# A change to a kernel

A Trainium2 kernel in Tile. Each change is traced through the code before it is run; then its result is given, and at the end why.

## The inputs

From the reference program:

~~~python
D_MODEL = 1024
BATCH = 1
SEQ = 512
DEPTH = 1
CTX_LEN = 256
GRID_W = 64
GLA_HEADS = 4
GLA_DK = 128
GLA_DV = 256
GLA_RANK = 16
GLA_TAU = 16.0
GLA_CHUNK = 64
GLA_QK = GLA_HEADS * GLA_DK
GLA_V = GLA_HEADS * GLA_DV
RET_HEADS = 4
RET_DK = 128
RET_DV = 256
RET_CHUNK = 128
RET_QK = RET_HEADS * RET_DK
RET_V = RET_HEADS * RET_DV
ROPE_BASE = 10000.0
N_GROUPS = 4
EXPERTS_PER_GROUP = 8
N_EXPERTS = N_GROUPS * EXPERTS_PER_GROUP
TOP_K = 2
EXPERT_FF = 256
MOE_BLOCK = 128
NORM_EPS = 1e-6
IN_SPLITS = (GLA_QK, GLA_QK, GLA_V, GLA_V, GLA_RANK, GLA_RANK,
             RET_QK, RET_QK, RET_V, RET_V, D_MODEL, D_MODEL)
IN_WIDTH = sum(IN_SPLITS)
kernel_name = 'hybrid_gla_retention_hmoe_dit_block'
_drawn_inputs = setup_inputs
def setup_inputs(seed: int = 0) -> dict:
    key = jax.random.key(seed)
    ks = jax.random.split(key, 24)
    def nrm(k, shape, scale):
        return jax.random.normal(k, shape, jnp.float32) * scale
    D = D_MODEL
    return {
        'x': nrm(ks[0], (BATCH, SEQ, D), 1.0),
        'c': nrm(ks[1], (BATCH, D), 1.0),
        'ctx': nrm(ks[2], (BATCH, CTX_LEN, D), 1.0),
        'c_ctx': nrm(ks[3], (D,), 1.0),
        'w_ada': nrm(ks[4], (DEPTH, D, 6 * D), D ** -0.5),
        'b_ada': nrm(ks[5], (DEPTH, 6 * D), 0.02),
        'norm_mix': 1.0 + nrm(ks[6], (DEPTH, D), 0.05),
        'norm_ffn': 1.0 + nrm(ks[7], (DEPTH, D), 0.05),
        'w_in': nrm(ks[8], (DEPTH, D, IN_WIDTH), D ** -0.5),
        'gla_lr_w': nrm(ks[9], (DEPTH, 2, GLA_RANK, GLA_QK), GLA_RANK ** -0.5),
        'gla_lr_b': nrm(ks[10], (DEPTH, 2, GLA_QK), 0.1),
        'gla_norm': 1.0 + nrm(ks[11], (DEPTH, GLA_DV), 0.05),
        'w_branch_gla': nrm(ks[12], (DEPTH, GLA_V, D), GLA_V ** -0.5),
        'w_branch_ret': nrm(ks[13], (DEPTH, RET_V, D), RET_V ** -0.5),
        'w_out': nrm(ks[14], (DEPTH, D, D), D ** -0.5),
        'w_router_group': nrm(ks[15], (DEPTH, D, N_GROUPS), D ** -0.5),
        'b_router_group': nrm(ks[16], (DEPTH, N_GROUPS), 0.01),
        'w_router_expert': nrm(ks[17], (DEPTH, D, N_EXPERTS), D ** -0.5),
        'b_router_expert': nrm(ks[18], (DEPTH, N_EXPERTS), 0.01),
        'w_expert_gate': nrm(ks[19], (DEPTH, N_EXPERTS, D, EXPERT_FF), D ** -0.5),
        'w_expert_up': nrm(ks[20], (DEPTH, N_EXPERTS, D, EXPERT_FF), D ** -0.5),
        'w_expert_down': nrm(ks[21], (DEPTH, N_EXPERTS, EXPERT_FF, D), EXPERT_FF ** -0.5),
        'norm_final': 1.0 + nrm(ks[22], (D,), 0.05),
    }
def setup_inputs(seed=0):
    import zlib
    import numpy as np
    out = dict(_drawn_inputs(seed))
    spreads = {}
    factors = {'b_router_group': 5.789, 'b_router_expert': 2.854, 'gla_lr_b': 2.741}
    for name, (base, spread) in spreads.items():
        noise = np.random.default_rng([zlib.crc32(name.encode()), seed]).standard_normal(out[name].shape)
        drawn = base * np.exp(spread * noise) if base else spread * noise
        out[name] = __import__('jax').numpy.asarray(drawn.astype(out[name].dtype))
    for name, factor in factors.items():
        out[name] = (out[name] * factor).astype(out[name].dtype)
    return out
~~~

## The kernel

This version passes the check below. Parts that the changes do not touch are left out, as marked.

~~~python
import math
from contextlib import ExitStack, nullcontext
from functools import partial
import numpy as np
import concourse.bass as bass
import concourse.tile as tile
from concourse import mybir
from concourse._compat import with_exitstack
F32 = mybir.dt.float32
F32R = mybir.dt.float32r
I32 = mybir.dt.int32
U8 = mybir.dt.uint8
U32 = mybir.dt.uint32
AF = mybir.ActivationFunctionType
OP = mybir.AluOpType
PSUM = bass.MemoryType.PSUM
D = 1024
T = 512
TC = 256
NK = 8
H = 4
DK = 128
DV = 256
EPS = 1e-6
TAU = 16.0
RSQ = DK ** -0.5
LEVELS = (64, 32, 16, 8, 4, 2, 1)
C_GQ, C_GK, C_GV, C_GG = 0, 512, 1024, 2048
C_LR, C_RQ, C_RK, C_RV, C_RG, C_MG, C_MR = 3072, 3104, 3616, 4128, 5152, 6176, 7200
V_C, V_CC, V_NM, V_NF, V_BA, V_GN, V_LB, V_N = 0, 8, 16, 24, 32, 80, 82, 90
K_ID, K_DM, K_QF, K_QB, K_KD, K_CO, K_SI, K_TR, K_N = 0, 128, 640, 1152, 1664, 1688, 2200, 2712, 2840
N4 = 24
N2 = 24
N1 = 9
NR = 9
NY = 4
NS = 3
NE = 9
NR = 5
SM = 4
SB = 3
def constants():
    k = np.zeros((128, K_N), np.float32)
    p = np.arange(128)
    k[:, K_ID:K_ID + 128] = np.eye(128)
    hh = np.arange(H, dtype=np.float64)
    lf, lb = np.log1p(-2.0 ** (-5.0 - hh)), np.log1p(-2.0 ** (-5.5 - hh))
    s, t = p[:, None].astype(np.float64), p[None, :].astype(np.float64)
    for h in range(H):
        k[:, K_DM + 128 * h:K_DM + 128 * (h + 1)] = RSQ * np.where(
            s <= t, np.exp(np.minimum((t - s) * lf[h], 0)), np.exp(np.minimum((s - t) * lb[h], 0)))
        k[:, K_QF + 128 * h:K_QF + 128 * (h + 1)] = np.exp((t + 1) * lf[h])
        k[:, K_QB + 128 * h:K_QB + 128 * (h + 1)] = np.exp((128 - t) * lb[h])
        k[:, K_KD + h] = RSQ * np.exp((127 - p) * lf[h])
        k[:, K_KD + 4 + h] = RSQ * np.exp(p * lb[h])
        k[:, K_KD + 8 + h] = RSQ * np.exp((255 - p) * lf[h])
        k[:, K_KD + 12 + h] = RSQ * np.exp((128 + p) * lb[h])
    inv = (np.float32(10000.0) ** (-np.arange(32, dtype=np.float32) / np.float32(32))).astype(np.float32)
    tt = np.arange(T)
    for i, pos in enumerate((tt // 64, tt % 64)):
        ang = pos.astype(np.float32)[:, None] * inv[None, :]
        co, si = np.cos(ang), np.sin(ang)
        for c in range(4):
            r = slice(128 * c, 128 * (c + 1))
            b = 128 * c + 64 * i
            k[:, K_CO + b:K_CO + b + 64] = np.concatenate([co[r], co[r]], 1)
            k[:, K_SI + b:K_SI + b + 64] = np.concatenate([-si[r], si[r]], 1)
    k[:, K_TR:K_TR + 128] = (p[:, None] < p[None, :])
    m = np.zeros((128, len(LEVELS), 128), np.float32)
    for i, L in enumerate(LEVELS):
        m[:, i] = (p[:, None] // (2 * L) == p[None, :] // (2 * L)) & (p[:, None] // L != p[None, :] // L)
    sm = np.ones((128, T), np.float32)
    sm[:, ::128] = 0
    return k, m.reshape(128, -1), sm
LGF = [float(math.exp(128 * math.log1p(-2.0 ** (-5.0 - h)))) for h in range(H)]
LGB = [float(math.exp(128 * math.log1p(-2.0 ** (-5.5 - h)))) for h in range(H)]
@with_exitstack
def kernel_body(ctx: ExitStack, tc: tile.TileContext, io, dbg=None):
    nc = tc.nc
    dbg = dbg or {}
    sb = ctx.enter_context(tc.tile_pool(name="sb", bufs=1))
    ps = ctx.enter_context(tc.tile_pool(name="ps", bufs=1, space=PSUM))
    dram = ctx.enter_context(tc.tile_pool(name="dram", bufs=1, space=bass.MemoryType.DRAM))
    st_x, st_w = ExitStack(), ExitStack()
    px = st_x.enter_context(tc.tile_pool(name="px", bufs=1, side="right", reuse_waits="tile"))
    pw = st_w.enter_context(tc.tile_pool(name="pw", bufs=1, reuse_waits="tile"))
    def t4(shape, name, dt=F32):
        return sb.tile(shape, dt, name=name, tag="s4", bufs=N4)
    def t2(shape, name, dt=F32):
        return pw.tile(shape, dt, name=name, tag="s2", bufs=N2)
    def t1(shape, name, dt=F32):
        return pw.tile(shape, dt, name=name, tag="s1", bufs=N1)
    def small(n, name, bufs=4):
        return sb.tile([128, n], F32, name=name, bufs=bufs)
    def pj(shape=(128, 512)):
        return ps.tile(list(shape), F32, name="pj", bufs=4)
    def sc(shape=(128, 512)):
        return ps.tile(list(shape), F32, name="sc", bufs=4)
    def rsqrt(var, n, name, eng, half=False, plus=None):
        v, y, a = small(n, name + "v"), small(n, name + "y"), small(n, name + "a")
        if plus is None:
            nc.vector.tensor_scalar(v, var, EPS, None, op0=OP.add)
        else:
            nc.vector.scalar_tensor_tensor(v, var, EPS, plus, op0=OP.add, op1=OP.add)
        nc.vector.tensor_scalar(y.bitcast(I32), v.bitcast(I32), -0.5, float(0x5f3759df), op0=OP.mult, op1=OP.add)
        eng.tensor_scalar(v, v, -0.5, None, op0=OP.mult)
        for _ in range(3):
            if n == 1 and eng is nc.vector:
                eng.scalar_tensor_tensor(a, y, y, v, op0=OP.mult, op1=OP.mult)
            else:
                eng.tensor_mul(a, y, y)
                eng.tensor_mul(a, a, v)
            if eng is nc.vector:
                eng.scalar_tensor_tensor(y, a, 1.5, y, op0=OP.add, op1=OP.mult)
            else:
                eng.tensor_scalar(a, a, 1.5, None, op0=OP.add)
                eng.tensor_mul(y, y, a)
        if half:
            eng.tensor_scalar(y, y, 0.5, None, op0=OP.mult)
        return y
    vecs = t1([V_N, 128], "vecs")
    for name, at, n in (("c", V_C, 8), ("c_ctx", V_CC, 8), ("norm_mix", V_NM, 8), ("norm_ffn", V_NF, 8),
                        ("b_ada", V_BA, 48), ("gla_norm", V_GN, 2), ("gla_lr_b", V_LB, 8)):
        src = io[name]
        nc.sync.dma_start(vecs[at:at + n], bass.AP(tensor=src.tensor, offset=src.offset, ap=[[128, n], [1, 128]]))
    idt = sb.tile([128, 128], F32, name="idt")
# ... lines 127 to 132 left out
    def load_ada(col):
        t = t4([128, NK, 128], "wada")
        nc.sync.dma_start(t, io["w_ada"][0].rearrange("(k p) c -> p k c", p=128)[:, :, col:col + 128])
        return t
# ... lines 137 to 139 left out
    def const(a, n, name, f):
        t = f([128, n], name)
        nc.scalar.dma_start(t, io["k_consts"][:, a:a + n])
        return t
    kd = sb.tile([128, 24], F32, name="kd")
    nc.scalar.dma_start(kd, io["k_consts"][:, K_KD:K_KD + 24])
    tri = sb.tile([128, 128], F32, name="tri")
    nc.scalar.dma_start(tri, io["k_consts"][:, K_TR:K_TR + 128])
    ones = sb.tile([128, 128], F32, name="ones")
# ... lines 149 to 160 left out
    dmat = const(K_DM, 512, "dmat", lambda sh, n: px.tile(sh, F32, name=n))
# ... lines 162 to 165 left out
    vT = sb.tile([128, V_N], F32, name="vT")
    nc.vector.tensor_copy(vT, vp[:, :V_N])
    scT = sb.tile([128, 2, 8], F32, name="scT")
    nc.scalar.activation(scT.rearrange("p a k -> p (a k)"), vT[:, V_C:V_C + 16], AF.Silu)
    bsc = sb.tile([128, 8], F32, name="bsc")
    nc.vector.tensor_scalar(bsc, vT[:, V_BA + 8:V_BA + 16], 1.0, None, op0=OP.add)
    ss = sb.tile([128, 6], F32, name="ss")
# ... lines 173 to 183 left out
    for j in range(NK):
# ... lines 185 to 191 left out
        row = sb.tile([2, 2, 128], F32, name="adarow", bufs=2)
# ... lines 193 to 200 left out
        for b, n, dh, dl in ((0, 4, xh, xl), (1, 2, ch, cl)):
            per = 8 // n
            if j % per == 0:
                if b:
                    xt[b] = t4([128, per, n * 128], "xh1", F32R), t4([128, per, n * 128], "xl1", F32R)
                else:
                    xt[b] = tuple(px.tile([128, per, n * 128], F32R, name=f"x{a}0_{j}") for a in "hl")
# ... lines 208 to 217 left out
    items = []
    def wsrc(src, r0, r1, c0, c1):
        return src[r0:r1, c0:c1].rearrange("(k p) c -> p k c", p=128)
    P3 = ((0, 0), (1, 0), (0, 1))
    def mm_tok(accs, w, a, first):
        wh, wl = w
        for out, (th, tl), sl, start in accs:
            for k in range(4):
                kk = 4 * a + k
                for n, (xi, wi) in enumerate(P3):
                    x = (th, tl)[xi][kk][:, sl]
                    nc.tensor.matmul(out, x, (wh, wl)[wi][:, k], start=(start and first and k == 0 and n == 0),
                                     stop=(a == 1 and k == 3 and n == 2), skip_group_check=True)
    def mm_feat(accs, w, a, first):
        wh, wl = w
        for out, (th, tl), f, start in accs:
            for k in range(4):
                kk = 4 * a + k
                for n, (xi, wi) in enumerate(P3):
                    nc.tensor.matmul(out, (wh, wl)[wi][:, k, 128 * f:128 * (f + 1)], (th, tl)[xi][kk],
                                     start=(start and first and k == 0 and n == 0),
                                     stop=(a == 1 and k == 3 and n == 2), skip_group_check=True)
    XL, XC = (xh, xl), (ch, cl)
    w_in = io["w_in"][0]
    def tok_block(src, col, X, with_ctx, done):
        st = {}
        def run(a, w):
            if a == 0:
                st["b"] = [pj((128, 2, 256)) for _ in range(3 if with_ctx else 2)]
            b = st["b"]
            accs = [(b[i // 2][:, i % 2], X, slice(128 * i, 128 * (i + 1)), i % 2 == 0) for i in range(4)]
            if with_ctx:
                accs += [(b[2][:, i], XC, slice(128 * i, 128 * (i + 1)), i == 0) for i in range(2)]
            mm_tok(accs, w, a, a == 0)
            if a == 1:
                done(*b)
        for a in range(2):
            items.append((wsrc(src, 512 * a, 512 * a + 512, col, col + 256), partial(run, a)))
    def feat_block(src, col, X, with_ctx, done):
        st = {}
        def run(a, w):
            if a == 0:
                st["b"] = [pj() for _ in range(3 if with_ctx else 2)]
            b = st["b"]
            accs = [(b[f], X, f, True) for f in range(2)]
            if with_ctx:
                accs += [(b[2][:, 256 * f:256 * (f + 1)], XC, f, f == 0) for f in range(2)]
            mm_feat(accs, w, a, a == 0)
            if a == 1:
                done(*b)
        for a in range(2):
            items.append((wsrc(src, 512 * a, 512 * a + 512, col, col + 256), partial(run, a)))
# ... lines 270 to 274 left out
    lrT = px.tile([64, T + TC], F32, name="lrT")
    for X, at, n in ((XL, 0, T), (XC, T, TC)):
# ... lines 277 to 282 left out
    Q, KK, KC, V, VC, G = {}, {}, {}, {}, {}, {}
    OG = {}
    gens = []
    B = {}
    def gates(pr):
        held, last = [], None
# ... lines 289 to 313 left out
    def gate_out(h):
        for b in range(2):
            th = t2([128, 2, 256], "th")
            g = G[h][:, 2 * b:2 * b + 2]
            nc.scalar.activation(th, g, AF.Tanh, scale=0.5)
            nc.gpsimd.tensor_mul(th, th, g)
            nc.gpsimd.tensor_add(g, g, th)
    def gla_head(h):
# ... lines 322 to 342 left out
        S = [t2([128, 2, 256], "S")]
# ... lines 344 to 383 left out
        A = t2([128, 4, 128], "A")
# ... lines 385 to 436 left out
    def ret_head(h):
# ... lines 438 to 445 left out
        S = [t2([128, 2, 256], "S")]
# ... lines 447 to 478 left out
        A = t2([128, 4, 128], "A")
# ... lines 480 to 488 left out
        mv = sb.tile([128, 4, 2], F32, name="mv", bufs=2)
        for c in range(4):
# ... lines 491 to 494 left out
            bn = sb.tile([128, 6], F32, name="bn", bufs=2)
# ... lines 496 to 508 left out
    def keep_v(h):
        def done(p0, p1, p2):
            V[h] = t4([128, 4, 256], "v")
            nc.scalar.copy(V[h][:, 0:2], p0)
            nc.scalar.copy(V[h][:, 2:4], p1)
            VC[h] = t2([128, 2, 256], "vc")
            nc.scalar.copy(VC[h], p2)
        return done
    def keep_g(h, gen):
        def done(p0, p1):
            G[h] = t4([128, 4, 256], "g")
            nc.scalar.copy(G[h][:, 0:2], p0)
            nc.scalar.copy(G[h][:, 2:4], p1)
            gens.append(gen(h % 4))
            if h == 1:
                gens.append(gates(1))
        return done
    def keep_gk(h):
        def done(p0, p1, p2):
            for i, p in enumerate((p0, p1)):
                KK[h + i] = t2([128, T], "k")
                nc.scalar.copy(KK[h + i], p)
                KC[h + i] = t1([128, TC], "kc")
                nc.scalar.copy(KC[h + i], p2[:, 256 * i:256 * (i + 1)])
        return done
    def keep_gq(h):
        def done(p0, p1):
            for i, p in enumerate((p0, p1)):
                Q[h + i] = t2([128, T], "q")
                nc.scalar.activation(Q[h + i], p, AF.Copy, scale=RSQ)
        return done
# ... lines 540 to 571 left out
    ada_b = [t4([128, D], f"adab{g}") for g in range(4)]
    def late_ada():
# ... lines 574 to 595 left out
        nc.sync.dma_start(nfb, bass.AP(tensor=io["norm_ffn"].tensor, offset=io["norm_ffn"].offset, ap=[[0, 128], [1, D]]))
        nc.vector.scalar_tensor_tensor(ada_b[2], ada_b[2], 1.0, nfb, op0=OP.add, op1=OP.mult)
# ... lines 598 to 603 left out
        col = sb.tile([128, 2, 8], F32, name="col")
# ... lines 605 to 616 left out
    hres = [None] * 4
    def transpose_out(h):
        for f in range(2):
# ... lines 620 to 624 left out
            if h < 4:
                gn = vT[:, V_GN + f:V_GN + f + 1]
                nc.scalar.activation(o[:, 0], p, AF.Copy, scale=gn)
                nc.vector.scalar_tensor_tensor(o[:, 1], p, gn, o[:, 0], op0=OP.mult, op1=OP.subtract)
            else:
                nc.scalar.copy(o[:, 0], p)
                nc.vector.tensor_sub(o[:, 1], p, o[:, 0])
            oT[2 * h + f] = o
        OG.pop(h)
    def keep_m(j):
        def done(p0, p1):
            for f, p in enumerate((p0, p1)):
                SG[2 * j + f] = t2([128, T], "sg")
                nc.scalar.activation(SG[2 * j + f], p, AF.Tanh, scale=0.5)
        return done
    def merge(br, j):
        def done(p0, p1):
            for f, p in enumerate((p0, p1)):
                i = 2 * j + f
                g = SG.pop(i)
                nc.vector.scalar_tensor_tensor(g, g, 1.0, p, op0=OP.add, op1=OP.mult)
                if br == 0:
                    Y1[i] = g
                else:
                    nc.gpsimd.tensor_add(g, g, Y1.pop(i))
                    yh[i], yl[i] = t2([128, T], "yh", F32R), t2([128, T], "yl", F32R)
                    nc.scalar.copy(yh[i], g)
                    nc.vector.tensor_sub(yl[i], g, yh[i])
        return done
    class Branch:
        def __init__(self, br, part):
            self.br, self.part = br, part
        def __getitem__(self, k):
            h = 4 * self.br + k // 2
            if 2 * h not in oT:
                transpose_out(h)
            return oT[8 * self.br + k][:, self.part]
    for br, (cm, wb) in enumerate(((C_MG, "w_branch_gla"), (C_MR, "w_branch_ret"))):
        for j in range(4):
            feat_block(w_in, cm + 256 * j, XL, False, keep_m(j))
        for j in range(4):
            feat_block(io[wb][0], 256 * j, (Branch(br, 0), Branch(br, 1)), False, merge(br, j))
    xf_d = dram.tile([T, D], F32, name="xf_d")
    ys_d = dram.tile([2 * T + 128, D], F32, name="ys_d")
    wr = sb.tile([128, NK, 40], F32, name="wr")
    rb = sb.tile([128, 40], F32, name="rb")
    nc.gpsimd.memset(wr[:, :, 4:8], 0.0)
    nc.gpsimd.memset(rb[:, 4:8], -3.0e38)
    nc.scalar.dma_start(wr[:, :, 0:4], io["w_router_group"][0].rearrange("(k p) c -> p k c", p=128))
    nc.scalar.dma_start(wr[:, :, 8:], io["w_router_expert"][0].rearrange("(k p) c -> p k c", p=128))
    for name, c0, c1 in (("b_router_group", 0, 4), ("b_router_expert", 8, 40)):
        nc.scalar.dma_start(rb[:, c0:c1], bass.AP(tensor=io[name].tensor, offset=io[name].offset,
                                                  ap=[[0, 128], [1, c1 - c0]]))
    def iota(shape, name, pattern, base=0, mult=0):
        t = sb.tile(shape, F32, name=name)
        nc.gpsimd.iota(t, pattern=pattern, base=base, channel_multiplier=mult, allow_small_or_imprecise_dtypes=True)
        return t
    iot = iota([128, 128], "iot", [[1, 128]])
    tok1 = iota([128, 4, 1], "tok1", [[128, 4], [0, 1]], mult=1)
    blk = iota([128, 9], "blk", [[128, 9]])
    oh = sb.tile([128, 4, 2, 32], F32, name="oh")
    wk = sb.tile([128, 4, 2], F32, name="wk")
    pre = sb.tile([128, 4, 32], F32, name="pre")
    tot = sb.tile([128, 32], F32, name="tot")
    cpos = sb.tile([128, 4, 2], F32, name="cpos")
    lg = sb.tile([128, 4, 40], F32, name="lg")
    mg = sb.tile([128, 4, 8], F32, name="mg")
    me = sb.tile([128, 4, 8], F32, name="me")
    os_ = sb.tile([128, 4, 32], F32, name="os")
    X = mybir.AxisListType.X
    starts = sb.tile([128, 33], F32, name="starts")
    nc.gpsimd.memset(starts[:, 0:1], 0.0)
    SS, CN, last = {}, [], {}
    def add_rows(i, cs, p, w):
        r = hres[i]
        nc.vector.tensor_mul(w, p, ada_b[0][:, cs])
        nc.vector.tensor_add(r[:, cs], r[:, cs], w)
    def squares(i, n, w):
        if n == 0:
            SS[i] = small(2, "hss", 4)
        nc.scalar.activation(w, hres[i][:, 512 * n:512 * (n + 1)], AF.Square, scale=1.0 / 32.0,
                             accum_out=SS[i][:, n:n + 1])
    def route_rows(i):
        r, ss, xf = hres[i], SS.pop(i), t4([128, D], "xf")
        hT = t4([128, NK, 128], "hT")
        pl = sc((128, 40))
# ... lines 711 to 729 left out
        gi, ei = (sb.tile([128, 8], U32, name=n, bufs=2) for n in ("gi", "ei"))
# ... lines 731 to 747 left out
    def gate_weights():
        ge, gw, e2, z = (sb.tile([128, 4] + sh, F32, name=n) for n, sh in (("ge", [4]), ("gw", []), ("e2", []), ("z", [])))
        nc.vector.tensor_sub(ge, lg[:, :, 0:4], mg[:, :, 0:1].to_broadcast([128, 4, 4]))
        nc.scalar.activation(ge, ge, AF.Exp)
        nc.vector.tensor_sub(e2, me[:, :, 1], me[:, :, 0])
        nc.scalar.activation(e2, e2, AF.Exp)
        nc.vector.tensor_reduce(gw, ge, axis=X, op=OP.add)
        nc.vector.scalar_tensor_tensor(z, e2, 1.0, gw, op0=OP.add, op1=OP.mult)
        nc.vector.reciprocal(wk[:, :, 0], z)
        nc.vector.tensor_mul(wk[:, :, 1], wk[:, :, 0], e2)
    wo = {}
    def out_stream(j):
        def done(p0, p1):
            w = t4([128, 4, 256], "rsd")
            for i in range(4):
                add_rows(i, slice(256 * j, 256 * (j + 1)), (p0, p1)[i // 2][:, i % 2], w[:, i])
            if j == 1:
                for b in range(2):
                    w = t4([128, 2, 512], "sqj")
                    for i in (2 * b, 2 * b + 1):
                        squares(i, 0, w[:, i % 2])
        tok_block(io["w_out"][0], 256 * j, (yh, yl), False, done)
    def out_tiles(j, a, w):
        wo[j, a] = w
        if (j, a) != (3, 1):
            return
        for i in range(4):
            p = pj()
            for c in range(2):
                for b in range(2):
                    mm_tok([(p[:, 256 * c:256 * (c + 1)], (yh, yl), slice(128 * i, 128 * (i + 1)), c == 0)],
                           wo[2 + c, b], b, b == 0)
                if c == 0 and i:
                    route_rows(i - 1)
            w = t4([128, 2, 512], "rsd")
            add_rows(i, slice(512, 1024), p, w[:, 0])
            squares(i, 1, w[:, 1])
        route_rows(3)
        wo.clear()
    n_wo = len(items)
    for j in range(2):
        out_stream(j)
    for j in range(2, 4):
        for a in range(2):
            items.append((wsrc(io["w_out"][0], 512 * a, 512 * a + 512, 256 * j, 256 * j + 256), partial(out_tiles, j, a)))
    n_pre = len(items)
    XS = []
    tokI = sb.tile([128, 8], I32, name="tokI")
    ctl = sb.tile([1, 64], I32, name="ctl")
    def sort_tokens():
        cn = CN[0]
        nc.vector.tensor_tensor_scan(starts[:, 1:], ones[:, :32], cn[:, 4], 0.0, OP.mult, OP.add)
        a, b = t4([128, 4, 32], "sta"), t4([128, 4, 2, 32], "stb")
        nc.vector.tensor_add(a, cn[:, 0:4], starts[:, None, 0:32].to_broadcast([128, 4, 32]))
        nc.vector.tensor_mul(b, a[:, :, None, :].to_broadcast([128, 4, 2, 32]), oh)
        nc.vector.tensor_reduce(cpos, b, axis=X, op=OP.add)
        cp = cpos.rearrange("p i k -> p (i k)")
        ge = sb.tile([128, 8, 9], F32, name="cge")
        nc.vector.tensor_tensor(ge, cp[:, :, None].to_broadcast([128, 8, 9]), blk[:, None, :].to_broadcast([128, 8, 9]),
                                OP.is_ge)
        oj = sb.tile([128, 8, 8], F32R, name="oj")
        sm = sb.tile([128, 8], F32, name="sm")
        nc.vector.tensor_reduce(sm, ge[:, :, 1:9], axis=X, op=OP.add)
        nc.gpsimd.tensor_sub(oj, ge[:, :, 0:8], ge[:, :, 1:9])
        nc.vector.scalar_tensor_tensor(sm, sm, -128.0, cp, op0=OP.mult, op1=OP.add)
        nc.gpsimd.tensor_mul(oj.rearrange("p (i k) j -> p i k j", k=2), oj.rearrange("p (i k) j -> p i k j", k=2),
                             tok1[:, :, :, None].to_broadcast([128, 4, 2, 8]))
        tab = sc((128, 8))
        P = t4([128, 8, 128], "P", F32R)
        for m in range(8):
            nc.vector.tensor_scalar(P[:, m], iot, sm[:, m:m + 1], None, op0=OP.is_equal)
            nc.tensor.matmul(tab, P[:, m], oj[:, m], start=(m == 0), stop=(m == 7))
        last["tok"] = nc.vector.tensor_copy(tokI, tab)
        nc.gpsimd.memset(XS[0][:, :, 1024:], 0.0)
        for j in range(4):
            fetch(j)
        nc.scalar.copy(ctl[:, 0:32], starts[0:1, 0:32])
        nc.scalar.copy(ctl[:, 32:64], cn[0:1, 4])
        nc.scalar.copy(pre, cn[:, 0:4])
        nc.scalar.copy(tot, cn[:, 4])
    XG = []
    def fetch(j):
        XG.append(y4(j))
        gather(XG[j], tokI[:, j:j + 1], T)
    fl = sb.tile([128, 3, 32], F32, name="fl")
    cum = sb.tile([128, 96], F32, name="cum")
    bno = sb.tile([128, 1], F32, name="bno")
    nc.gpsimd.memset(bno, 0.0)
    pcol = iota([128, 1], "pcol", [[0, 1]], mult=1)
    rowI = sb.tile([128, 8], I32, name="rowI")
    def overflow():
        nc.vector.tensor_tensor(fl, tot[:, None, :].to_broadcast([128, 3, 32]), blk[:, 1:4, None].to_broadcast([128, 3, 32]),
                                OP.is_gt)
        nc.vector.tensor_tensor_scan(cum, ones[:, :96], fl.rearrange("p l e -> p (l e)"), 0.0, OP.mult, OP.add)
        n = sb.tile([1, 1], I32, name="extra")
        nc.vector.tensor_copy(n, cum[0:1, 95:96])
        return nc.values_load(n, min_val=0, max_val=7)
    EX = {}
    def sorted_block(j):
        if j == 0:
            EX[0] = {"x": xe(0)}
        for b in range(2):
            p = sc((128, 4, 128))
            for k in range(4):
                kk = 4 * b + k
                nc.tensor.transpose(p[:, k], XG[j][:, 128 * kk:128 * (kk + 1)], ident)
            o = XS[0][:, 4 * b:4 * b + 4, 128 * j:128 * (j + 1)]
            if j == 0:
                h, l = EX[0]["x"]
                bs = slice(4 * b, 4 * b + 4)
                nc.scalar.copy(h[:, bs], p)
                nc.vector.tensor_sub(l[:, bs], p, h[:, bs])
            if b:
                nc.vector.tensor_copy(o, p)
            else:
                nc.scalar.copy(o, p)
        if j < 4:
            fetch(j + 4)
    IOff = bass.IndirectOffsetOnAxis
    def gather(buf, idx, rows, src=None):
        return nc.gpsimd.indirect_dma_start(out=buf, out_offset=None, in_=xf_d if src is None else src,
                                            in_offset=IOff(ap=idx, axis=0), bounds_check=rows - 1, oob_is_err=False)
    ACT, DVE, STE = mybir.EngineType.Activation, mybir.EngineType.DVE, mybir.EngineType.Pool
    STQ = nc.gpsimd
    PM = []
    def after(eng):
        return tc.issue_after(last[eng].ins) if eng in last else nullcontext()
    RING = {}
    def ring(kind, n, size, make):
        r = RING.setdefault(kind, [])
        if n < size:
            r.append(make())
        return r[n % size]
    def m1k(name, n, dt=F32):
        return ring(name, n, 2, lambda: PM[0].tile([128, 256], dt, name=name, tag="m1", bufs=6))
    def pm4(name, dt=F32):
        return PM[0].tile([128, D], dt, name=name, tag="m4", bufs=NR + 8)
    def y4(n):
        return ring("y", n, 4, lambda: pm4("y"))
    def xe(e):
        return tuple(ring(n, e, 2, lambda: pm4(n, F32R)).rearrange("p (k t) -> p k t", t=128) for n in ("xeh", "xel"))
    def take(e):
        with after(ACT), after(DVE):
            s = nc.values_load(ctl[0:1, e:e + 1], engines=[ACT, DVE], min_val=0, max_val=1024)
        x = XS[0][:, :, bass.ds(s, 128)]
        h, l = xe(e)
        last[ACT] = nc.scalar.copy(h, x)
        last[DVE] = nc.vector.tensor_sub(l, x, h)
        EX[e] = {"x": (h, l)}
    def gate_up(e, a, u, w):
        st = EX[e]
        if a == 0 and u == 0:
            st["gu"] = pj((128, 2, 256))
        for k in range(4):
            kk = 4 * a + k
            for n, (xi, wi) in enumerate(P3):
                nc.tensor.matmul(st["gu"][:, u], st["x"][xi][:, kk], w[wi][:, k],
                                 start=(a == 0 and u == 0 and k == 0 and n == 0), stop=(a == 1 and k == 3 and n == 2),
                                 skip_group_check=True)
        if a == 1 and u == 0 and e + 1 < 32:
            take(e + 1)
        if a == 1 and u == 1:
            hid = m1k("hid", e)
            nc.scalar.activation(hid, st["gu"][:, 0], AF.Silu)
            nc.vector.tensor_mul(hid, hid, st["gu"][:, 1])
            st["hid"] = hid
            if e == 0:
                hidden(0)
    def hidden(e):
        st = EX[e]
        p = sc((128, 2, 128))
        for k in range(2):
            nc.tensor.transpose(p[:, k], st["hid"][:, 128 * k:128 * (k + 1)], ident)
        hh, hl = (m1k(n, e, F32R).rearrange("p (k t) -> p k t", t=128) for n in ("hh", "hl"))
        nc.scalar.copy(hh, p)
        nc.vector.tensor_sub(hl, p, hh)
        st["h"] = hh, hl
    def down_proj(e, n2, w):
        st = EX[e]
        if n2 == 0:
            st["y"] = y4(8 + e)
        p = pj()
        for k in range(2):
            for n, (xi, wi) in enumerate(P3):
                nc.tensor.matmul(p, st["h"][xi][:, k], w[wi][:, k], start=(k == 0 and n == 0),
                                 stop=(k == 1 and n == 2))
        if n2 == 0 and e + 1 < 32:
            hidden(e + 1)
        if n2 == 0:
            nc.scalar.copy(st["y"][:, 0:512], p)
        else:
            nc.vector.tensor_copy(st["y"][:, 512:], p)
        if n2 == 1:
            if e:
                store(e - 1)
            if e == 31:
                store(e)
    def store(e):
        with after(STE):
            s = nc.values_load(ctl[0:1, e:e + 1], engines=[STE], min_val=0, max_val=1024)
            c = nc.values_load(ctl[0:1, 32 + e:33 + e], engines=[STE], min_val=0, max_val=512)
        sts = []
        for q in range(4):
            d = STQ.dma_start(ys_d[bass.ds(s + 32 * q, 32)], EX[e]["y"][32 * q:32 * q + 32], cond=c > 32 * q)
            for o in sts:
                tc.declare_no_dep(d.ins, o.ins, reason="rows of other slots")
            sts.append(d)
        last[STE] = sts[-1]
        del EX[e]
    for e in range(33):
        if e < 32:
            for a in range(2):
                for u, name in enumerate(("w_expert_gate", "w_expert_up")):
                    items.append((wsrc(io[name][0, e], 512 * a, 512 * a + 512, 0, 256), partial(gate_up, e, a, u)))
        if e:
            for n2 in range(2):
                items.append((wsrc(io["w_expert_down"][0, e - 1], 0, 256, 512 * n2, 512 * n2 + 512),
                              partial(down_proj, e - 1, n2)))
    raws, staged = {}, {}
    state = {"loaded": 0, "split": 0}
    ada = late_ada()
    gens.append(gates(0))
    def load(n):
        src = items[n][0]
        if n < n_pre:
            raw = t4([128, src.shape[1], src.shape[2]], "raw")
        else:
            m = n - n_pre
            raw = ring("raw", m, NE + NR, lambda: t4([128, D], "raw") if m < NE else pm4("raw"))
            raw = raw.rearrange("p (k c) -> p k c", k=src.shape[1])
        nc.sync.dma_start(raw, src)
        raws[n] = raw
    def split_h(n):
        raw = raws[n]
        parts = []
        for a in range(2):
            if n_wo + 4 <= n < n_pre:
                t = pwo[0].tile(list(raw.shape), F32R, name=f"wo{n - n_wo}{a}")
            elif n < n_pre:
                t = t4(list(raw.shape), "wh" if a == 0 else "wl", F32R)
            else:
                t = ring("wh" if a == 0 else "wl", n - n_pre, SM + 1, lambda: t4([128, D], "wh" if a == 0 else "wl", F32R))
                t = t.rearrange("p (k c) -> p k c", k=raw.shape[1])
            parts.append(t)
        nc.scalar.copy(parts[0], raw)
        staged[n] = tuple(parts)
    def split_l(n):
        h, l = staged[n]
        eng = nc.gpsimd if n > n_pre + SB and (n - n_pre) % 6 == 2 else nc.vector
        return eng.tensor_sub(l, raws.pop(n), h)
    def split(n):
        split_h(n)
        split_l(n)
    pwo, st_o = [], ExitStack()
    def upto(key, n, f):
        while state[key] <= min(n, len(items) - 1):
            f(state[key])
            state[key] += 1
    def pump(steps):
        while steps and gens:
            try:
                next(gens[0])
                steps -= 1
            except StopIteration:
                gens.pop(0)
    n_mr = n_wo - 8
    for i in range(-2, len(items)):
        if i == len(items) - 60:
            nc.vector.tensor_copy(rowI, cpos.rearrange("p i k -> p (i k)"))
        if i == len(items) - 8:
            extra = overflow()
        if i == len(items) - 60:
            nfin = t4([128, D], "nfin")
            nc.scalar.dma_start(nfin, bass.AP(tensor=io["norm_final"].tensor, offset=io["norm_final"].offset,
                                              ap=[[0, 128], [1, D]]))
        if i == n_mr:
            st_x.close()
            pwo.append(st_o.enter_context(tc.tile_pool(name="pwo", bufs=1, side="right", reuse_waits="tile")))
        if i == n_wo - 4:
            for j in range(4):
                hres[j] = t4([128, D], "hres")
                nc.scalar.dma_start(hres[j], io["x"][0, 128 * j:128 * (j + 1)])
        if i < n_pre:
            upto("loaded", min(i + 4 if i < n_wo else i + 5, n_pre - 1), load)
            upto("split", min(i + 2 if i < n_wo else i + 3, n_pre - 1), split)
            if i >= n_wo:
                upto("loaded", n_pre + NE - 1, load)
        if i == n_pre:
            st_o.close()
            XS.append(ctx.enter_context(tc.tile_pool(name="pxs", bufs=1, side="right", reuse_waits="tile")).tile(
                [128, NK, 1152], F32, name="XS"))
            st_w.close()
            PM.append(ctx.enter_context(tc.tile_pool(name="pm", bufs=1, reuse_waits="tile")))
            upto("loaded", i + NE + NR - 1, load)
            with tc.issue_after(last["route"].ins):
                for n in range(i, i + SB):
                    split_h(n)
            sort_tokens()
            with tc.issue_after(last["tok"].ins):
                for n in range(i, i + SB):
                    first = split_l(n)
                gate_weights()
            state["split"] = i + SB
            with tc.issue_after(first.ins):
                sorted_block(0)
        if i >= n_pre:
            upto("split", i + SM, split)
            upto("loaded", i + NE + NR + SM, load)
        if i >= 0:
            items[i][1](staged.pop(i))
            if i == n_pre:
                for j in range(1, 4):
                    sorted_block(j)
            elif i == n_pre + 1:
                for j in range(4, 8):
                    sorted_block(j)
            if i < n_pre:
                pump(3)
                if i >= 12:
                    next(ada, None)
    with tc.For_i(0, extra, 1) as b:
        nc.vector.tensor_scalar(bno, bno, 1.0, None, op0=OP.add)
        big, v = (t4([128, 3, 32], n) for n in ("big", "bigv"))
        nc.vector.scalar_tensor_tensor(big, cum.rearrange("p (l e) -> p l e", l=3), bno, fl, op0=OP.is_equal, op1=OP.mult)
        oe, ol = sb.tile([128, 1], F32, name="oe"), sb.tile([128, 1], F32, name="ol")
        nc.vector.tensor_mul(v, big, iot[:, None, 0:32].to_broadcast([128, 3, 32]))
        nc.vector.tensor_reduce(oe, v.rearrange("p l e -> p (l e)"), axis=X, op=OP.add)
        nc.vector.tensor_mul(v, big, blk[:, 1:4, None].to_broadcast([128, 3, 32]))
        nc.vector.tensor_reduce(ol, v.rearrange("p l e -> p (l e)"), axis=X, op=OP.add)
        orw = sb.tile([128, 1], F32, name="orw")
        nc.vector.tensor_mul(v, big, starts[:, None, 0:32].to_broadcast([128, 3, 32]))
        nc.vector.tensor_reduce(orw, v.rearrange("p l e -> p (l e)"), axis=X, op=OP.add)
        nc.vector.scalar_tensor_tensor(orw, ol, pcol, orw, op0=OP.add, op1=OP.add)
        octl = sb.tile([1, 1], I32, name="octl")
        nc.vector.tensor_copy(octl, oe[0:1])
        e = nc.values_load(octl, min_val=0, max_val=31)
        lp, mk = (sb.tile([128, 8], F32, name=n) for n in ("olp", "omk"))
        ohe = t4([128, 4, 2, 32], "ohe")
        nc.vector.tensor_mul(ohe, oh, pre[:, :, None, :].to_broadcast([128, 4, 2, 32]))
        nc.vector.tensor_reduce(lp, ohe.rearrange("p i k e -> p (i k) e"), axis=X, op=OP.add)
        nc.vector.tensor_scalar(lp, lp, ol, None, op0=OP.subtract)
        me1 = t4([128, 32], "me1")
        nc.vector.tensor_scalar(me1, iot[:, 0:32], oe, None, op0=OP.is_equal)
        nc.vector.tensor_mul(ohe, oh, me1[:, None, None, :].to_broadcast([128, 4, 2, 32]))
        nc.vector.tensor_reduce(mk, ohe.rearrange("p i k e -> p (i k) e"), axis=X, op=OP.add)
        nc.vector.scalar_tensor_tensor(mk, lp, 0.0, mk, op0=OP.is_ge, op1=OP.mult)
        nc.vector.scalar_tensor_tensor(mk, lp, 128.0, mk, op0=OP.is_lt, op1=OP.mult)
        ot1 = sb.tile([128, 4, 2], F32, name="ot1")
        nc.vector.scalar_tensor_tensor(ot1, mk.rearrange("p (i k) -> p i k", k=2), 1.0,
                                       tok1.to_broadcast([128, 4, 2]), op0=OP.mult, op1=OP.mult)
        nc.vector.tensor_add(ot1, ot1, mk.rearrange("p (i k) -> p i k", k=2))
        tb = sc((128, 1))
        P = t4([128, 8, 128], "P")
# ... lines 1101 to 1103 left out
        off, ov = sb.tile([128, 1], F32, name="off"), sb.tile([128, 1], F32, name="ov")
        oi, orow = sb.tile([128, 1], I32, name="oi"), sb.tile([128, 1], I32, name="orow")
# ... lines 1106 to 1110 left out
        nc.gpsimd.memset(xg, 0.0)
        gather(xg, oi, T)
        xt3 = t4([128, NK, 128], "xo")
        for b2 in range(2):
# ... lines 1115 to 1120 left out
        for u, name in enumerate(("w_expert_gate", "w_expert_up")):
            for a in range(2):
                w = t4([128, 4, 256], "raw")
                nc.sync.dma_start(w, io[name][0, bass.ds(e, 1)].rearrange("o (a k p) c -> a p (o k) c", a=2, p=128)[a])
                for k in range(4):
                    nc.tensor.matmul(pg[:, u], xt3[:, 4 * a + k], w[:, k], start=(a == 0 and k == 0),
                                     stop=(a == 1 and k == 3))
        hid = t4([128, 256], "hid")
        nc.scalar.activation(hid, pg[:, 0], AF.Silu)
# ... lines 1130 to 1136 left out
        for n2 in range(2):
            w = t4([128, 2, 512], "raw")
            nc.sync.dma_start(w, io["w_expert_down"][0, bass.ds(e, 1), :, 512 * n2:512 * (n2 + 1)].rearrange(
                "o (k p) c -> p (o k) c", p=128))
            p = pj()
            for k in range(2):
                nc.tensor.matmul(p, hT[:, k], w[:, k], start=(k == 0), stop=(k == 1))
            nc.scalar.copy(y[:, 512 * n2:512 * (n2 + 1)], p)
        nc.gpsimd.indirect_dma_start(out=ys_d, out_offset=IOff(ap=orow, axis=0), in_=y, in_offset=None,
                                     bounds_check=2 * T - 1, oob_is_err=False)
    nfin = t4([128, D], "nfin")
    nc.scalar.dma_start(nfin, bass.AP(tensor=io["norm_final"].tensor, offset=io["norm_final"].offset,
                                      ap=[[0, 128], [1, D]]))
    Y = []
    for i in range(4):
        Y.append((t4([128, D], "ya"), t4([128, D], "yb")))
        for k in range(2):
            gather(Y[i][k], rowI[:, 2 * i + k:2 * i + k + 1], 2 * T, ys_d[0:2 * T])
    for i, (ya, yb) in enumerate(Y):
        s1 = small(1, "fs")
        nc.scalar.activation(ya, ya, AF.Copy, scale=wk[:, i, 0:1])
        nc.vector.scalar_tensor_tensor(ya, yb, wk[:, i, 1:2], ya, op0=OP.mult, op1=OP.add)
        nc.vector.tensor_mul(ya, ya, ada_b[3])
        (nc.vector if i == 3 else nc.gpsimd).tensor_add(ya, ya, hres[i])
        nc.scalar.activation(yb, ya, AF.Square, scale=1.0 / 32.0, accum_out=s1)
        rs = rsqrt(s1, 1, "fr", nc.vector)
        nc.vector.scalar_tensor_tensor(ya, ya, rs, nfin, op0=OP.mult, op1=OP.mult)
        nc.sync.dma_start(io["out"][0, 128 * i:128 * (i + 1)], ya)
_INS = ['x', 'c', 'ctx', 'c_ctx', 'w_ada', 'b_ada', 'norm_mix', 'norm_ffn', 'w_in', 'gla_lr_w', 'gla_lr_b',
        'gla_norm', 'w_branch_gla', 'w_branch_ret', 'w_out', 'w_router_group', 'b_router_group',
        'w_router_expert', 'b_router_expert', 'w_expert_gate', 'w_expert_up', 'w_expert_down', 'norm_final']
def kernel(**inputs):
    import concourse.bacc as bacc
    from concourse.bass_utils import run_bass_kernel_spmd
    nc = bacc.Bacc("TRN2", target_bir_lowering=False, num_devices=1)
    k, m, s = constants()
    given = {n: np.ascontiguousarray(inputs[n]) for n in _INS}
    given.update(k_consts=k, k_masks=m, k_smask=s)
    arrays, io = {}, {}
    for n, a in given.items():
        arrays[f"in_{n}"] = a
        io[n] = nc.dram_tensor(f"in_{n}", a.shape, mybir.dt.from_np(a.dtype), kind="ExternalInput").ap()
    io["out"] = nc.dram_tensor("out_0", (1, T, D), F32, kind="ExternalOutput").ap()
    with tile.TileContext(nc) as tc:
        kernel_body(tc, io)
    r = run_bass_kernel_spmd(nc, [arrays], core_ids=[0])
    return r.results[0]["out_0"]
~~~

## The check

Each version is built for the chip and then run in the instruction-level simulator with its race detector on. The run must end, and the outputs must be finite and agree with the reference within bounds. A version can fail by a data race, a semaphore race, a deadlock, NaN or inf, wrong values, a read of memory that it has not written, or a refusal by the build. The simulator fills memory that was never written with NaN and refuses most reads of bytes that still belong to an earlier tile. Tile gives a tile its slot at its first write; tiles of one tag take their slots in the order in which the code first writes them, while other ready work may be reordered; a deadlock over slots is found when the kernel is built.

## Change 1, to the kernel above

~~~diff
--- before.py
+++ after.py
@@ -24,6 +24,7 @@
 EPS = 1e-6
 TAU = 16.0
 RSQ = DK ** -0.5
+NYS = 2 * T + 96
 LEVELS = (64, 32, 16, 8, 4, 2, 1)
 C_GQ, C_GK, C_GV, C_GG = 0, 512, 1024, 2048
 C_LR, C_RQ, C_RK, C_RV, C_RG, C_MG, C_MR = 3072, 3104, 3616, 4128, 5152, 6176, 7200
@@ -665,7 +666,7 @@
         for j in range(4):
             feat_block(io[wb][0], 256 * j, (Branch(br, 0), Branch(br, 1)), False, merge(br, j))
     xf_d = dram.tile([T, D], F32, name="xf_d")
-    ys_d = dram.tile([2 * T + 128, D], F32, name="ys_d")
+    ys_d = dram.tile([NYS + 128, D], F32, name="ys_d")
     wr = sb.tile([128, NK, 40], F32, name="wr")
     rb = sb.tile([128, 40], F32, name="rb")
     nc.gpsimd.memset(wr[:, :, 4:8], 0.0)
@@ -793,7 +794,9 @@
     n_pre = len(items)
     XS = []
     tokI = sb.tile([128, 8], I32, name="tokI")
-    ctl = sb.tile([1, 64], I32, name="ctl")
+    ctl = sb.tile([1, 100], I32, name="ctl")
+    yst = sb.tile([128, 32], F32, name="yst")
+    gap = iota([128, 4, 8], "gap", [[32, 4], [0, 8]])
     def sort_tokens():
         cn = CN[0]
         nc.vector.tensor_tensor_scan(starts[:, 1:], ones[:, :32], cn[:, 4], 0.0, OP.mult, OP.add)
@@ -835,6 +838,34 @@
     nc.gpsimd.memset(bno, 0.0)
     pcol = iota([128, 1], "pcol", [[0, 1]], mult=1)
     rowI = sb.tile([128, 8], I32, name="rowI")
+    def result_rows():
+        t = tot.rearrange("p (a g) -> p g a", g=4)
+        y = yst.rearrange("p (a g) -> p g a", g=4)
+        inc, pos, row = t4([128, 4, 8], "inc"), t4([128, 4, 32], "pos"), t4([128, 4, 2, 32], "row")
+        tp = t4([128, 4, 8], "tp")
+        nc.vector.tensor_copy(tp, t)
+        nc.vector.tensor_tensor_scan(inc.rearrange("p g a -> p (g a)"), ones[:, :32], tp.rearrange("p g a -> p (g a)"),
+                                     0.0, OP.mult, OP.add)
+        nc.vector.tensor_add(inc, inc, gap)
+        nc.vector.tensor_sub(y, inc, tp)
+        nc.vector.tensor_copy(ctl[:, 64:96], yst[0:1])
+        nc.vector.tensor_copy(ctl[:, 96:100], inc[0:1, :, 7])
+        nc.gpsimd.tensor_add(pos, pre, yst[:, None, :].to_broadcast([128, 4, 32]))
+        nc.gpsimd.tensor_mul(row, pos[:, :, None, :].to_broadcast([128, 4, 2, 32]), oh)
+        rf = t4([128, 8], "rowF")
+        nc.vector.tensor_reduce(rf, row.rearrange("p i k e -> p (i k) e"), axis=X, op=OP.add)
+        nc.vector.tensor_copy(rowI, rf)
+        z = t4([32, D], "zero")
+        nc.gpsimd.memset(z, 0.0)
+        zs = []
+        for g in range(3):
+            with after(STE):
+                r = nc.values_load(ctl[0:1, 96 + g:97 + g], engines=[STE], min_val=0, max_val=2 * T + 64)
+            last[STE] = STQ.dma_start(ys_d[bass.ds(r, 32)], z)
+            for o in zs:
+                tc.declare_no_dep(last[STE].ins, o.ins, reason="rows of other groups")
+            zs.append(last[STE])
+    STS = []
     def overflow():
         nc.vector.tensor_tensor(fl, tot[:, None, :].to_broadcast([128, 3, 32]), blk[:, 1:4, None].to_broadcast([128, 3, 32]),
                                 OP.is_gt)
@@ -944,15 +975,16 @@
                 store(e)
     def store(e):
         with after(STE):
-            s = nc.values_load(ctl[0:1, e:e + 1], engines=[STE], min_val=0, max_val=1024)
+            s = nc.values_load(ctl[0:1, 64 + e:65 + e], engines=[STE], min_val=0, max_val=NYS)
             c = nc.values_load(ctl[0:1, 32 + e:33 + e], engines=[STE], min_val=0, max_val=512)
         sts = []
         for q in range(4):
             d = STQ.dma_start(ys_d[bass.ds(s + 32 * q, 32)], EX[e]["y"][32 * q:32 * q + 32], cond=c > 32 * q)
-            for o in sts:
+            for o in sts + [o for l in STS[-3:] for o in l]:
                 tc.declare_no_dep(d.ins, o.ins, reason="rows of other slots")
             sts.append(d)
         last[STE] = sts[-1]
+        STS.append(sts)
         del EX[e]
     for e in range(33):
         if e < 32:
@@ -1012,14 +1044,8 @@
                 gens.pop(0)
     n_mr = n_wo - 8
     for i in range(-2, len(items)):
-        if i == len(items) - 60:
-            nc.vector.tensor_copy(rowI, cpos.rearrange("p i k -> p (i k)"))
         if i == len(items) - 8:
             extra = overflow()
-        if i == len(items) - 60:
-            nfin = t4([128, D], "nfin")
-            nc.scalar.dma_start(nfin, bass.AP(tensor=io["norm_final"].tensor, offset=io["norm_final"].offset,
-                                              ap=[[0, 128], [1, D]]))
         if i == n_mr:
             st_x.close()
             pwo.append(st_o.enter_context(tc.tile_pool(name="pwo", bufs=1, side="right", reuse_waits="tile")))
@@ -1061,6 +1087,7 @@
             elif i == n_pre + 1:
                 for j in range(4, 8):
                     sorted_block(j)
+                result_rows()
             if i < n_pre:
                 pump(3)
                 if i >= 12:
@@ -1075,7 +1102,7 @@
         nc.vector.tensor_mul(v, big, blk[:, 1:4, None].to_broadcast([128, 3, 32]))
         nc.vector.tensor_reduce(ol, v.rearrange("p l e -> p (l e)"), axis=X, op=OP.add)
         orw = sb.tile([128, 1], F32, name="orw")
-        nc.vector.tensor_mul(v, big, starts[:, None, 0:32].to_broadcast([128, 3, 32]))
+        nc.vector.tensor_mul(v, big, yst[:, None, :].to_broadcast([128, 3, 32]))
         nc.vector.tensor_reduce(orw, v.rearrange("p l e -> p (l e)"), axis=X, op=OP.add)
         nc.vector.scalar_tensor_tensor(orw, ol, pcol, orw, op0=OP.add, op1=OP.add)
         octl = sb.tile([1, 1], I32, name="octl")
@@ -1143,7 +1170,7 @@
                 nc.tensor.matmul(p, hT[:, k], w[:, k], start=(k == 0), stop=(k == 1))
             nc.scalar.copy(y[:, 512 * n2:512 * (n2 + 1)], p)
         nc.gpsimd.indirect_dma_start(out=ys_d, out_offset=IOff(ap=orow, axis=0), in_=y, in_offset=None,
-                                     bounds_check=2 * T - 1, oob_is_err=False)
+                                     bounds_check=NYS - 1, oob_is_err=False)
     nfin = t4([128, D], "nfin")
     nc.scalar.dma_start(nfin, bass.AP(tensor=io["norm_final"].tensor, offset=io["norm_final"].offset,
                                       ap=[[0, 128], [1, D]]))
@@ -1151,7 +1178,7 @@
     for i in range(4):
         Y.append((t4([128, D], "ya"), t4([128, D], "yb")))
         for k in range(2):
-            gather(Y[i][k], rowI[:, 2 * i + k:2 * i + k + 1], 2 * T, ys_d[0:2 * T])
+            gather(Y[i][k], rowI[:, 2 * i + k:2 * i + k + 1], NYS, ys_d[0:NYS])
     for i, (ya, yb) in enumerate(Y):
         s1 = small(1, "fs")
         nc.scalar.activation(ya, ya, AF.Copy, scale=wk[:, i, 0:1])
~~~

### Trace

1. The diff, hunk by hunk.
- `NYS = 2 * T + 96` is 1120. `ys_d` grows from 1152 to 1248 rows in DRAM.
- `ctl` grows to 100 int32 on one partition. New persistent `sb` tiles are `yst` [128, 32] and `gap` [128, 4, 8].
- `result_rows()` is new. It takes six tiles with `t4` (tag `s4`): `inc`, `pos`, `row`, `tp`, `rowF`, `zero`. It writes `yst`, `ctl[64:100]` and `rowI`, and issues three DMAs into `ys_d`.
- `store` reads its row from `ctl[64 + e]` and drops dependencies against the last three stores (`STS[-3:]`).
- The `rowI` copy and the first `nfin` at `len(items) - 60` go away.
- `result_rows()` is called after item `n_pre + 1`.
- The overflow loop uses `yst`. Its scatter bound and the final gather use NYS.

2. Layout arithmetic. With `"p (a g) -> p g a", g=4`, expert e has g = e % 4 and a = e // 4. `inc` becomes the inclusive count in (g, a) order plus 32g, and `y = inc - tp` is the start plus 32g. Group 0 ends at `inc[:, 0, 7]` and group 1 starts 32 rows later. Group 3 ends at 1024 + 96 = 1120 = NYS. The largest store slice is 1120 + 96 + 32 = 1248 rows, exactly the tensor. The gap write is at most 1088 + 32 = 1120. Indices close.

3. Does a store overrun rows of an unordered store? Block q is written only if `c > 32 * q`, so a store passes its own count by at most 31 rows. Those rows belong to later experts of the same group (e + 4, e + 8 and so on), to the 32-row gap or, behind group 3, to the rows of `ys_d` from NYS on. Stores e-1, e-2 and e-3 lie in other groups, so the dropped pairs are disjoint; e-4 and older are not in the exclusion list. The three zero writes go to three different gaps, and no dependency between a zero write and a store is dropped. No overlap is left unordered by the declared lines.

4. Operands. `nc.gpsimd.iota`, `tensor_add` and `tensor_mul` act on SBUF tiles only, so the rule that GpSimd cannot reach PSUM is not touched. The scan reads `ones[:, :32]` and `tp`, which the line above it writes. `ctl[:, 64:96]` comes from `yst[0:1]`, written through the view `y`, and `ctl[:, 96:100]` comes from `inc[0:1, :, 7]`, four elements. `tot` and `pre` are written by `nc.scalar.copy` at the end of `sort_tokens`, before this call. `rowI` now has one writer, the copy from `rf`, ahead of the final gather. Writers exist for each name.

5. Where do six new `s4` tiles find slots? The tag has `N4 = 24`. Tiles of that tag alive when `result_rows` is reached, by their last printed use:
- `hres[0..3]`: read by the closing loop `tensor_add(ya, ya, hres[i])`. Four slots.
- `ada_b[3]`: read by `tensor_mul(ya, ya, ada_b[3])` in the closing loop. One slot.
- raw ring: `ring("raw", m, NE + NR, lambda: t4([128, D], "raw") if m < NE else pm4("raw"))` with `NE = 9`. Nine tiles in `s4`, each reused as m, m + 14, m + 28 up to the end of 192 expert items.
- `wh` and `wl` rings: `ring(..., n - n_pre, SM + 1, lambda: t4(...))` with `SM = 4`. Five each, ten slots, reused every five items up to the end.

The sum is 4 + 1 + 9 + 10 = 24. Parts of `route_rows` and `late_ada` are left out, but nothing unseen can lower this count, since every one of these tiles has a printed later use.

6. Are all 24 already first written before `inc`? The nine raws are requested by `upto("loaded", n_pre + NE - 1, load)` while `i >= n_wo`. At `i == n_pre`, `SB = 3` gives wh and wl for m = 0, 1, 2, so 4 + 1 + 9 + 6 = 20 are held, and `sta`, `stb` and `P` fit in the remaining four. Then `upto("split", i + SM, split)` takes m = 3 and 4, filling the last four once the sort's temporaries are released. At `i == n_pre + 1` the split of m = 5 reuses ring entry 0 and takes no new slot. `result_rows()` follows. Tiles of one tag are first written in code order, so `tp` (written first), `inc` and the rest come after the ring tiles.

7. Does any of the 24 come free without `result_rows`? A ring tile is released only after its last accessor. For `wh` and `wl` those are among the last five items; for a raw tile the last split comes among the last fourteen loads. So the first free slot needs nearly all of the 32 experts to have been processed. `hres` and `ada_b[3]` are free only after the closing loop.

8. Can the experts run on without it? `store(e)` now loads `ctl[0:1, 64 + e:65 + e]`, written by `tensor_copy(ctl[:, 64:96], yst[0:1])`, which needs `y = inc - tp`. Before the change it needed for its row only `ctl[e]` from `starts`, written in `sort_tokens`. Trip by trip:
- e = 0: `st["y"] = y4(8)`, ring index 0. Its result is copied in; `store(0)` is issued from `down_proj(1, 1)` and waits on `ctl[64]`.
- e = 1, 2, 3: indices 1, 2, 3. Their copies complete and their stores wait too.
- e = 4: `y4(12)` is index 0 again, the same tile. `nc.scalar.copy(st["y"][:, 0:512], p)` overwrites what `store(0)` has yet to read, so it must wait for it.

Expert 4's down projection then keeps its PSUM `p`, one of four `pj` buffers, and the later gate, up and down products need `pj` buffers in order. The remaining items cannot reach item 192, so the ring tiles keep their slots.

9. The cycle is therefore: `tp` and `inc` wait for an `s4` slot; the slot waits for the last use of a ring tile; that use waits for expert 4 and on; expert 4 waits for `store(0)`; `store(0)` waits for `ctl[64]`; and `ctl[64]` waits for `inc`. Could reordering break it? Letting `tp` go earlier does not help, since code order of first writes within the tag puts it behind wh and wl for m = 3 and 4. Even one free slot would not be enough: `tp` and `inc` are live together at `nc.vector.tensor_sub(y, inc, tp)`.

10. Was the removed `nfin` a spare slot that proves slack? It was a `t4` at `len(items) - 60`, and no expert work read it, so it could wait for the tail of the rings without closing a cycle. Its removal frees nothing at `n_pre + 1`. The second `nfin` and `ya`/`yb` come after the rings end.

11. The overflow loop now reads `yst` and has bound NYS - 1. Some lines that form `orow` are left out, so the value given to unused lanes is unknown. This is reached only after the main loop, later than step 9.

12. Weighing. The row layout and the dropped dependencies hold by steps 2 and 3. The slot sum of exactly 24, with six more tiles demanded ahead of the work that frees any, holds on every schedule that keeps code order within the tag, and it is met first, while the kernel is built. The expected result is a deadlock over the `s4` slots at `result_rows`.

Verdict before the run: it deadlocks (chance of passing: 6 in 100).

### Result

The version deadlocked.

~~~text
DeadlockException: Deadlock detected!
Tile tp_7866 (needed by I-7867, InstTensorCopy from kernel.py::846) is waiting for a slot of tag 's4' of pool 'sb' (bufs=24); all of that tag's slots are held by adab3_593, hres_6752, hres_6754, hres_6756, hres_6758, raw_6924, raw_6926, raw_6928, raw_6930, raw_6932, raw_6934, raw_6936, raw_6938, raw_6940, wh_7630, wh_7633, wh_7636, wh_7729, wh_7733, wl_7631, wl_7634, wl_7637, wl_7730, wl_7734.
Tile pj_8712 (needed by I-8713, InstMatmult from kernel.py::935) is waiting for a slot of tag 'pj' (without tag= or offset=, a tile's tag is its name) of pool 'ps' (bufs=4); all of that tag's slots are held by pj_8534, pj_8550, pj_8661, pj_8677.
If the tiles on a line above must be live at the same time, raise bufs= for their tag or give some of them another tag.
  line 1207, in kernel: with tile.TileContext(nc) as tc:
~~~

## Trying a fix

Steps 5 to 9 found this fault. The message lists the 24 holders of 's4': adab3_593, four hres, nine raw, five wh and five wl. `tp_7866` waits for one, and pj_8712 is the experts' end of that cycle. The repair must give all six tiles memory off 's4'.

~~~diff
--- before.py
+++ after.py
@@ -842,6 +842,8 @@
         t = tot.rearrange("p (a g) -> p g a", g=4)
         y = yst.rearrange("p (a g) -> p g a", g=4)
-        inc, pos, row = t4([128, 4, 8], "inc"), t4([128, 4, 32], "pos"), t4([128, 4, 2, 32], "row")
-        tp = t4([128, 4, 8], "tp")
+        def tmp(shape, name):
+            return PM[0].tile(shape, F32, name=name, tag="m1", bufs=6)
+        inc, pos, row = tmp([128, 4, 8], "inc"), tmp([128, 4, 32], "pos"), tmp([128, 4, 2, 32], "row")
+        tp = tmp([128, 4, 8], "tp")
         nc.vector.tensor_copy(tp, t)
         nc.vector.tensor_tensor_scan(inc.rearrange("p g a -> p (g a)"), ones[:, :32], tp.rearrange("p g a -> p (g a)"),
@@ -853,14 +855,13 @@
         nc.gpsimd.tensor_add(pos, pre, yst[:, None, :].to_broadcast([128, 4, 32]))
         nc.gpsimd.tensor_mul(row, pos[:, :, None, :].to_broadcast([128, 4, 2, 32]), oh)
-        rf = t4([128, 8], "rowF")
+        rf = tmp([128, 8], "rowF")
         nc.vector.tensor_reduce(rf, row.rearrange("p i k e -> p (i k) e"), axis=X, op=OP.add)
         nc.vector.tensor_copy(rowI, rf)
-        z = t4([32, D], "zero")
-        nc.gpsimd.memset(z, 0.0)
+        z = XS[0][0:32, :, 1024:]
         zs = []
         for g in range(3):
             with after(STE):
                 r = nc.values_load(ctl[0:1, 96 + g:97 + g], engines=[STE], min_val=0, max_val=2 * T + 64)
-            last[STE] = STQ.dma_start(ys_d[bass.ds(r, 32)], z)
+            last[STE] = STQ.dma_start(ys_d[bass.ds(r, 32)].rearrange("p (k t) -> p k t", t=128), z)
             for o in zs:
                 tc.declare_no_dep(last[STE].ins, o.ins, reason="rows of other groups")
~~~

Five temporaries fit the six `m1` slots, whose ring tiles are first written later, from `hid` of expert 0; `row` fills exactly 1 KiB, so no space is added. The zeros come from `XS[0][0:32, :, 1024:]`, which `sort_tokens` clears and no sorted block writes. Remaining risks are the rearranged dynamic destination, the weakened store ordering, and the left-out lines that form `orow` under the wider bound. These leave a pass more likely than not. Chance of passing: 73 in 100.

The patched version passed the check.

The run confirms that the `s4` cycle is gone; the patched version was not run on a chip. The patch cures the fault. Five temporaries leave one of six `m1` slots, so expert 0's `hh` and `hl` wait for releases. "must give all six tiles memory off 's4'" is too strong: moving long-lived holders out would also do. The doubt about `orow` concerned left-out lines. No hunk was tested alone.

## Why change 1 failed

A tile gets its slot at its first write, in code order within its tag, and keeps it until its last use. Temporaries therefore may not wait for ring tiles whose last uses need the temporaries' own result. Before the change, `store(e)` took its row from `ctl[e]`, filled in `sort_tokens` from `starts`, so no store waited for an `s4` tile first written after the rings.

On a chip. The build stops while the instructions are being ordered, so no program exists and nothing reaches a chip.

The trace in hindsight. Steps 5 to 9 decided it and hold. Step 6 also names the waiting tile rightly, by first write and not by the order of the `t4` calls.

The first build stopped too early to test steps 2 and 3. The patched version keeps NYS, the group gaps and the `STS[-3:]` exclusions, and passed with them, for the inputs of the check. Step 11's doubt rests on left-out lines that form `orow`, and the result does not show whether the overflow loop ran a trip.

To carry over. When temporaries are added under a tag shared with long-lived tiles, count which tiles hold its slots at the new first write, and check whether work that must run to free one waits for the new tiles' result.
